# A change to a kernel

A Trainium2 kernel in Tile for eight cores. Each change is traced through the code before it is run; then its result is given, and at the end why.

## The inputs

From the reference program:

~~~python
D_MODEL = 2048
BATCH = 1
SEQ = 512
DEPTH = 1
HEAD_DIM = 64
A_HEADS = 8
A_WIDTH = A_HEADS * HEAD_DIM
DILATED_PAIRS = ((128, 1), (512, 4), (2048, 16))
B_WIDTH = 512
CONV_WIDTH = 31
C_Q_HEADS = 16
C_KV_HEADS = 2
C_WIDTH = C_Q_HEADS * HEAD_DIM
C_WINDOW = 128
MIX_WIDTH = A_WIDTH + B_WIDTH + C_WIDTH
IN_WIDTHS = (A_WIDTH, A_WIDTH, A_WIDTH,
             B_WIDTH, B_WIDTH,
             C_WIDTH, C_KV_HEADS * HEAD_DIM, C_KV_HEADS * HEAD_DIM)
IN_WIDTH = sum(IN_WIDTHS)
D_FF = -(-(8 * D_MODEL) // (3 * 256)) * 256
BLOCK = 128
EPS = 1e-6
kernel_name = "hybrid_dilated_conformer_swa_sink_block"
_drawn_inputs = setup_float32
def setup_float32(seed: int = 0) -> dict:
    key = jax.random.key(0)
    ks = jax.random.split(key, 17)
    f32 = jnp.float32
    nrm = lambda k, shp: jax.random.normal(k, shp, dtype=f32)
    return {
        "x": nrm(ks[0], (BATCH, SEQ, D_MODEL)),
        "norm1_g": 1.0 + 0.02 * nrm(ks[1], (DEPTH, D_MODEL)),
        "w_in": nrm(ks[2], (DEPTH, D_MODEL, IN_WIDTH)) * D_MODEL ** -0.5,
        "a_q_g": 1.0 + 0.02 * nrm(ks[3], (DEPTH, HEAD_DIM)),
        "a_k_g": 1.0 + 0.02 * nrm(ks[4], (DEPTH, HEAD_DIM)),
        "conv_w": nrm(ks[5], (DEPTH, CONV_WIDTH, B_WIDTH)) * CONV_WIDTH ** -0.5,
        "conv_b": 0.02 * nrm(ks[6], (DEPTH, B_WIDTH)),
        "conv_ln_g": 1.0 + 0.02 * nrm(ks[7], (DEPTH, B_WIDTH)),
        "conv_ln_b": 0.02 * nrm(ks[8], (DEPTH, B_WIDTH)),
        "c_q_g": 1.0 + 0.02 * nrm(ks[9], (DEPTH, HEAD_DIM)),
        "c_k_g": 1.0 + 0.02 * nrm(ks[10], (DEPTH, HEAD_DIM)),
        "c_sinks": 0.5 * nrm(ks[11], (DEPTH, C_Q_HEADS)),
        "w_out": nrm(ks[12], (DEPTH, MIX_WIDTH, D_MODEL)) * MIX_WIDTH ** -0.5,
        "norm2_g": 1.0 + 0.02 * nrm(ks[13], (DEPTH, D_MODEL)),
        "w_gate": nrm(ks[14], (DEPTH, D_MODEL, D_FF)) * D_MODEL ** -0.5,
        "w_up": nrm(ks[15], (DEPTH, D_MODEL, D_FF)) * D_MODEL ** -0.5,
        "w_down": nrm(ks[16], (DEPTH, D_FF, D_MODEL)) * D_FF ** -0.5,
    }
def setup_float32(seed=0):
    import zlib
    import numpy as np
    out = dict(_drawn_inputs(seed))
    spreads = {}
    factors = {'norm1_g': 6.191,
     'a_q_g': 8.0,
     'a_k_g': 8.0,
     'conv_b': 17.287,
     'conv_ln_g': 35.366,
     'conv_ln_b': 36.42,
     'c_q_g': 8.0,
     'c_k_g': 8.0,
     'c_sinks': 200.0,
     'norm2_g': 12.438}
    for name, (base, spread) in spreads.items():
        noise = np.random.default_rng([zlib.crc32(name.encode()), seed]).standard_normal(out[name].shape)
        drawn = base * np.exp(spread * noise) if base else spread * noise
        out[name] = __import__('jax').numpy.asarray(drawn.astype(out[name].dtype))
    for name, factor in factors.items():
        out[name] = (out[name] * factor).astype(out[name].dtype)
    return out
def setup_inputs():
    return {k: jnp.asarray(v).astype(jnp.bfloat16) for k, v in setup_float32(0).items()}
~~~

## The kernel

This version passes the check below. Lines that stand in the diff are not repeated here, as marked.

~~~python
# ... lines 1 to 9 stand in the diff
EPS = 1e-6
NEG = -1e30
GROUP = [list(range(8))]
ALL = ("core_a", "core_b", "hbm")
def input_shard_spec():
    return {
        "conv_w": (None, None, ALL),
        "conv_b": (None, ALL),
        "conv_ln_g": (None, ALL),
        "conv_ln_b": (None, ALL),
        "c_sinks": (None, ALL),
        "w_out": (None, None, ALL),
        "norm2_g": (None, ALL),
        "w_gate": (None, None, ALL),
        "w_up": (None, None, ALL),
        "w_down": (None, None, ALL),
    }
def _tables():
    i = np.arange(128)[:, None]
    j = np.arange(128)[None, :]
    ident = (i == j).astype(np.float32)
    ident2 = (i % 64 == np.arange(64)[None, :]).astype(np.float32)
    blk = (i // 64 == j // 64).astype(np.float32) / 64.0
    def mult(dist):
        m = ((dist >= 0) & (dist <= 128)).astype(np.float32)
        m += ((dist >= 0) & (dist % 4 == 0))
# ... lines 36 to 45 stand in the diff
    V, S, G, T = nc.vector, nc.scalar, nc.gpsimd, nc.tensor
    out = outs[0]
# ... lines 48 to 57 stand in the diff
    with cst as cp, main as mp, wk as wp, psp as pp, pst as pt:
        def bank():
# ... lines 60 to 71 stand in the diff
        xs = mp.tile([128, 4, 256], BF, name="xs")
        mixAB = mp.tile([128, 512], BF, name="mixAB")
        mixC = mp.tile([128, 512], BF, name="mixC")
        gAB = mp.tile([128, 8, 512], BF, name="gAB")
        gC = mp.tile([128, 8, 512], BF, name="gC")
        x1 = mp.tile([128, 2, 512], BF, name="x1")
        x1g = [mp.tile([128, 2, 256], BF, name=f"x1g{h}") for h in range(2)]
        gX = [mp.tile([128, 8, 512], BF, name=f"gX{h}") for h in range(2)]
        st1 = mp.tile([1, 1024], F32, name="st1")
        gst1 = mp.tile([8, 1024], F32, name="gst1")
        st2 = [mp.tile([1, 256], F32, name=f"st2{h}") for h in range(2)]
        gst2 = [mp.tile([8, 256], F32, name=f"gst2{h}") for h in range(2)]
        RB = mp.tile([128, 512], F32, name="RB")
        coll = tc.collective(
            replica_groups=GROUP,
# ... lines 87 to 93 stand in the diff
                sem_i[0] += 1
                inc = cc.remote_dma_broadcast_einops(dst, src, remote_sem=s, repeat=pattern)
                cc.wait_inc(s, inc, acquire=[dst])
# ... lines 97 to 381 stand in the diff
            gL = [lp.tile([128, 4, 256], BF, name=f"gL{h}") for h in range(2)]
            gO = [(gAB, gC)[r // 2][:, :, (r % 2) * 256:(r % 2) * 256 + 256] for r in range(4)]
# ... lines 384 to 393 stand in the diff
                sems=16,
            )
            with coll2 as cc:
                sem_i[0] = 0
                def bcast2(dst, src, pattern="R p f -> S p R f", sizes=None):
                    s = cc.sems[sem_i[0]]
                    sem_i[0] += 1
                    inc = cc.remote_dma_broadcast_einops(dst, src, remote_sem=s, repeat=pattern, sizes=sizes)
                    cc.wait_inc(s, inc, acquire=[dst])
# ... lines 403 to 411 stand in the diff
                    gx = gX[hf][:].rearrange("p r (m c) -> p (r m) c", m=2)
                    for i in range(6):
                        pg = bank()
                        pgv = pg[:].rearrange("p (t c) -> p t c", t=2)
                        at = wp.tile([128, 256], BF, name="at")
                        if i < 5:
                            for t in range(2):
                                for k in range(16):
                                    T.matmul(pgv[:, t, :], wgu[:, k, t * 768 + i * 128:t * 768 + (i + 1) * 128], gx[:, k, :], start=k == 0, stop=k == 15)
                            gu = wp.tile([128, 2, 256], BF, name="gu")
# ... lines 422 to 428 stand in the diff
                                T.matmul(pg[:, 0:256], wgu[:, k, 640:768], gx[:, k, :], start=k == 0, stop=k == 15)
                            gu = wp.tile([64, 2, 256], BF, name="gul")
                            V.tensor_tensor(gu[:, 0, :], pg[0:64, 0:256], Rh[0:64, :], A.mult)
# ... lines 432 to 438 stand in the diff
                    hf, r0 = rb // 2, (rb % 2) * 128
                    pd = bank()
                    n = 0
                    for i in range(5):
                        for r_ in range(8):
                            T.matmul(pd[:, 0:256], gA[hf][i][:, r_, r0:r0 + 128], wd[:, r_, i, :], start=n == 0, stop=False)
                            n += 1
                    for m in range(2):
                        T.matmul(pd[:, m * 128:(m + 1) * 128], x1[:, m, rb * 128:(rb + 1) * 128], ident, start=False, stop=False)
                    for a in range(4):
                        T.matmul(pd[:, 0:256], gL[hf][:, a, r0:r0 + 128], wdl[:, a, :], start=False, stop=a == 3)
                    ob = wp.tile([128, 256], BF, name="ob")
                    V.tensor_copy(ob[:], pd[:, 0:256])
                    bcast2(gO[rb], ob[:])
                    nc.sync.dma_start(out=out[0, rb * 128:(rb + 1) * 128, :].rearrange("p (r c) -> p r c", r=8), in_=gO[rb])
~~~

## The check

Each version is built for the chip and then run in the instruction-level simulator with its race detector on. The run must end, and the outputs must be finite and agree with the reference within bounds. A version can fail by a data race, a semaphore race, a deadlock, NaN or inf, wrong values, a read of memory that it has not written, or a refusal by the build. The simulator fills memory that was never written with NaN and refuses most reads of bytes that still belong to an earlier tile. Tile gives a tile its slot at its first write; tiles of one tag take their slots in the order in which the code first writes them, while other ready work may be reordered; a deadlock over slots is found when the kernel is built. The race detector takes semaphore waits and drains, with what follows from them, as order. Queue order serves between TensorE's matmuls and transposes, except in the row-tile case below; on another engine it does not order a compute instruction's write after an earlier compute instruction's read, whatever the distance. It also counts as data races, when nothing orders them, two engines on one PSUM bank and 32-partition quadrant, reads included; two matmuls from different row tiles of one tiling mode into one bank and quadrant; and two Pool instructions in which different Q7 cores both read or both write the same 16 partitions, the cores being counted from each operand's start partition. A wait on an engine's compute instruction covers its earlier compute instructions. Most reads of SBUF or PSUM bytes last written under another tensor's name are refused, padding included.

## Change 1, to the kernel above

~~~diff
--- before.py
+++ after.py
@@ -1,9 +1,11 @@
+import contextlib
 import numpy as np
 import ml_dtypes
 import concourse.bass as bass
 from concourse import mybir
 BF = mybir.dt.bfloat16
 F32 = mybir.dt.float32
+FR = mybir.dt.float32r
 A = mybir.AluOpType
 AF = mybir.ActivationFunctionType
 AX = mybir.AxisListType
@@ -36,10 +38,12 @@
         m += ((dist >= 0) & (dist % 16 == 0))
         return m
     mC = [np.where((128 * d + i - j >= 0) & (128 * d + i - j <= 127), 0.0, NEG) for d in (1, 0)]
-    mA = [np.where(mult(128 * d + i - j) > 0, 0.0, NEG) for d in (3, 2, 1, 0)]
-    nT = [mult(128 * d + j - i) for d in (0, 1, 2, 3)]
+    ms = [mult(128 * d + i - j) for d in (3, 2, 1, 0)]
+    ln = [np.where(m > 0, np.log(np.maximum(m, 1)), NEG).astype(np.float32) for m in ms]
+    hi = [m.astype(ml_dtypes.bfloat16).astype(np.float32) for m in ln]
+    lo = [np.where(m > 0, a - b, 0.0) for m, a, b in zip(ms, ln, hi)]
     t1 = np.concatenate([ident, ident2, blk], 1)
-    t2 = np.concatenate(mC + mA + nT, 1)
+    t2 = np.concatenate(mC + hi + lo, 1)
     return t1.astype(ml_dtypes.bfloat16), t2.astype(ml_dtypes.bfloat16)
 def kernel(tc, ins, outs):
     nc = tc.nc
@@ -48,10 +52,12 @@
     t1np, t2np = _tables()
     t1d = nc.inline_tensor(t1np, name="tab1")
     t2d = nc.inline_tensor(t2np, name="tab2")
+    dep_info = mybir.DependencyInfo(mybir.DependencyClass.Sync, mybir.DependencyReason.DATA)
+    def after(a, b):
+        tc.add_manual_dep(a.ins, b.ins.name, dep_info)
     cst = tc.sbuf_pool(name="cst", bufs=1)
     main = tc.sbuf_pool(name="main", bufs=1)
     wk = tc.sbuf_pool(name="wk", bufs=3)
-    import contextlib
     stack = contextlib.ExitStack()
     psp = tc.psum_pool(name="psp", bufs=6)
     pst = tc.psum_pool(name="pst", bufs=2)
@@ -60,12 +66,16 @@
             return pp.tile([128, 512], F32, name="bank", tag="bank")
         def bankb():
             return pt.tile([128, 1024], BF, name="bankb", tag="bankb")
+        LNEXP, SILU = "natural_log_exp_and_others", "silu_and_others"
+        act_order = tc.manual_schedule(engines={mybir.EngineType.Activation})
         t1 = cp.tile([128, 320], BF, name="t1")
         ident, ident2, blk = t1[:, 0:128], t1[:, 128:192], t1[:, 192:320]
+        identr = cp.tile([128, 128], FR, name="identr")
         ones = cp.tile([128, 128], BF, name="ones")
-        onesf = cp.tile([8, 128], F32, name="onesf")
-        vec = cp.tile([128, 24], F32, name="vec")
-        ckg = cp.tile([128, 2, 64], BF, name="ckg")
+        onesf = cp.tile([128, 128], F32, name="onesf")
+        g1 = cp.tile([128, 16], F32, name="g1")
+        vec = cp.tile([128, 8], F32, name="vec")
+        ckg = cp.tile([128, 64], BF, name="ckg")
         sink = cp.tile([128, 2], BF, name="sink")
         wo = mp.tile([128, 2, 8, 256], BF, name="wo")
         wgu = mp.tile([128, 16, 1408], BF, name="wgu")
@@ -87,7 +97,7 @@
             shared_outs=[gAB[:], gC[:], gst1[:], gX[0][:], gX[1][:], gst2[0][:], gst2[1][:]],
             sems=10,
         )
-        with tc.sbuf_pool(name="early", bufs=1) as ep, coll as cc:
+        with tc.sbuf_pool(name="early", bufs=1) as ep, coll as cc, act_order:
             sem_i = [0]
             def bcast(dst, src, pattern="R p f -> S p R f"):
                 s = cc.sems[sem_i[0]]
@@ -97,285 +107,319 @@
             hT = ep.tile([128, 16, 512], BF, name="hT")
             w = ep.tile([128, 16, 576], BF, name="w")
             t2 = ep.tile([128, 1280], BF, name="t2")
-            mskC, mskA, nT = t2[:, 0:256], t2[:, 256:768], t2[:, 768:1280]
+            mskC, mskH, mskL = t2[:, 0:256], t2[:, 256:768], t2[:, 768:1280]
+            g1s = ep.tile([16, 128], BF, name="g1s")
             stg = ep.tile([32, 128], BF, name="stg")
             cw = ep.tile([32, 64], BF, name="cw")
             w2 = ep.tile([128, 16], F32, name="w2")
             Wd = ep.tile([128, 16, 64], BF, name="Wd")
             hp = ep.tile([128, 544], BF, name="hp")
             ss = ep.tile([128, 4], F32, name="ss")
-            rstd = ep.tile([128, 4], F32, name="rstd")
-            qA = ep.tile([64, 512], BF, name="qA")
-            kA = ep.tile([64, 512], BF, name="kA")
-            qC = ep.tile([128, 512], BF, name="qC")
-            kC = ep.tile([128, 512], BF, name="kC")
-            vA = ep.tile([128, 4, 128], BF, name="vA")
-            vC = ep.tile([128, 4, 128], BF, name="vC")
-            ckn = ep.tile([128, 4, 2, 64], BF, name="ckn")
+            msx = ep.tile([128, 4], F32, name="msx")
+            e2x = ep.tile([128, 4], F32, name="e2x")
+            rs = ep.tile([128, 4], F32, name="rs")
+            dgR = ep.tile([128, 4, 128], F32, name="dgR")
+            dgE = ep.tile([128, 4, 128], BF, name="dgE")
+            RSB = ep.tile([128, 512], F32, name="RSB")
+            qA = ep.tile([64, 512], FR, name="qA")
+            kA = ep.tile([64, 512], FR, name="kA")
+            qC = ep.tile([128, 512], FR, name="qC")
+            kC = ep.tile([128, 512], FR, name="kC")
+            vA = ep.tile([128, 4, 64], BF, name="vA")
+            vC = ep.tile([128, 4, 64], BF, name="vC")
+            ckn = ep.tile([128, 4, 2, 64], FR, name="ckn")
+            px = stack.enter_context(tc.sbuf_pool(name="px", bufs=1))
+            x = px.tile([128, 4, 2048], BF, name="x")
+            S.dma_start(out=g1s[:], in_=ins["norm1_g"][0].rearrange("(k p) -> k p", p=128))
+            S.dma_start(out=t1[:], in_=t1d[:, :])
             V.memset(stg[:], 0.0)
             V.memset(cw[:], 0.0)
             V.memset(ones[:], 1.0)
             V.memset(onesf[:], 1.0)
             V.memset(hp[:], 0.0)
-            V.memset(vA[:], 1.0)
-            V.memset(vC[:], 1.0)
-            px = stack.enter_context(tc.sbuf_pool(name="px", bufs=1))
-            x = px.tile([128, 4, 2048], BF, name="x")
+            pid = nc.sync.partition_id()
+            kv = nc.sync.snap(pid // 4)
             xv = ins["x"][0]
-            for rb in range(4):
-                nc.sync.dma_start(out=x[:, rb, :], in_=xv[rb * 128:(rb + 1) * 128, :])
-            S.dma_start(out=t1[:], in_=t1d[:, :])
-            S.dma_start(out=stg[0:16, :], in_=ins["norm1_g"][0].rearrange("(k p) -> k p", p=128))
-            S.dma_start(out=cw[0:31, :], in_=ins["conv_w"][0])
-            S.dma_start(out=stg[16:18, :], in_=ins["norm2_g"][0].rearrange("(k p) -> k p", p=128))
-            for row, c0, nm in ((18, 0, "a_q_g"), (18, 64, "a_k_g"), (19, 0, "c_q_g"), (19, 64, "c_q_g"),
-                                (20, 0, "conv_b"), (21, 0, "conv_ln_g"), (22, 0, "conv_ln_b")):
-                S.dma_start(out=stg[row:row + 1, c0:c0 + 64], in_=ins[nm][0:1, :])
-            for d in range(2):
-                S.dma_start(out=ckg[:, d, :], in_=ins["c_k_g"][0:1, :].to_broadcast([128, 64]))
-            S.dma_start(out=sink[:], in_=ins["c_sinks"][0:1, :].to_broadcast([128, 2]))
-            S.dma_start(out=t2[:], in_=t2d[:, :])
-            pid = nc.sync.partition_id()
+            xr = xv.rearrange("(r p) c -> p r c", p=128)
             wi = ins["w_in"][0].rearrange("(k p) c -> p k c", p=128)
-            kv = nc.sync.snap(pid >> 2) if False else nc.sync.snap(pid // 4)
-            segs = [(0, 1536 + pid * 64, 64), (64, 2048 + pid * 64, 64), (128, 2560 + pid * 128, 128),
-                    (384, 3584 + kv * 64, 64), (320, 3712 + kv * 64, 64), (256, 1024 + pid * 64, 64),
-                    (448, pid * 64, 64), (512, 512 + pid * 64, 64)]
-            for c0, off, n in segs:
-                nc.sync.dma_start(out=w[:, :, c0:c0 + n], in_=wi[:, :, bass.ds(off, n)])
-            nc.sync.dma_start(out=xs[:], in_=xv.rearrange("(r p) c -> p r c", p=128)[:, :, bass.ds(pid * 256, 256)])
+            def load_w(c0, off, n, k0=0, k1=16):
+                nc.sync.dma_start(out=w[:, k0:k1, c0:c0 + n], in_=wi[:, k0:k1, bass.ds(off, n)])
+            for c in range(4):
+                nc.sync.dma_start(out=x[:, :, c * 512:c * 512 + 512], in_=xr[:, :, c * 512:c * 512 + 512])
+                if c % 2:
+                    load_w(0, 1536 + pid * 64, 64, c * 4 - 4, c * 4 + 4)
+                    load_w(64, 2048 + pid * 64, 64, c * 4 - 4, c * 4 + 4)
+            G.dma_start(out=cw[0:31, :], in_=ins["conv_w"][0])
+            G.dma_start(out=stg[0:2, :], in_=ins["norm2_g"][0].rearrange("(k p) -> k p", p=128))
+            for row, c0, nm in ((2, 0, "a_q_g"), (2, 64, "a_k_g"), (3, 0, "c_q_g"), (3, 64, "c_q_g"),
+                                (4, 0, "conv_b"), (5, 0, "conv_ln_g"), (6, 0, "conv_ln_b")):
+                G.dma_start(out=stg[row:row + 1, c0:c0 + 64], in_=ins[nm][0:1, :])
+            G.dma_start(out=ckg[:], in_=ins["c_k_g"][0:1, :].to_broadcast([128, 64]))
+            G.dma_start(out=sink[:], in_=ins["c_sinks"][0:1, :].to_broadcast([128, 2]))
+            load_w(128, 2560 + pid * 128, 128)
+            load_w(256, 1024 + pid * 64, 64)
+            load_w(320, 3712 + kv * 64, 64)
+            load_w(384, 3584 + kv * 64, 64)
+            nc.sync.dma_start(out=t2[:], in_=t2d[:, :])
+            load_w(448, pid * 64, 64)
+            load_w(512, 512 + pid * 64, 64)
+            nc.sync.dma_start(out=xs[:], in_=xr[:, :, bass.ds(pid * 256, 256)])
             wov = ins["w_out"][0]
+            nc.sync.dma_start(out=wo[:, 1, :, :], in_=wov[1024:2048, :].rearrange("(r p) c -> p r c", p=128))
             nc.sync.dma_start(out=wo[0:64, 0, :, :], in_=wov[0:512, :].rearrange("(r p) c -> p r c", p=64))
             nc.sync.dma_start(out=wo[64:128, 0, :, :], in_=wov[512:1024, :].rearrange("(r p) c -> p r c", p=64))
-            nc.sync.dma_start(out=wo[:, 1, :, :], in_=wov[1024:2048, :].rearrange("(r p) c -> p r c", p=128))
             wgv = ins["w_gate"][0].rearrange("(k p) c -> p k c", p=128)
             wuv = ins["w_up"][0].rearrange("(k p) c -> p k c", p=128)
+            for kc in range(2):
+                k8 = slice(kc * 8, kc * 8 + 8)
+                nc.sync.dma_start(out=wgu[:, k8, 0:256], in_=wgv[:, k8, 0:256])
+                nc.sync.dma_start(out=wgu[:, k8, 768:1024], in_=wuv[:, k8, 0:256])
+            gu2 = []
             for kc in range(4):
                 k4 = slice(kc * 4, kc * 4 + 4)
-                nc.sync.dma_start(out=wgu[:, k4, 0:704], in_=wgv[:, k4, :])
-                nc.sync.dma_start(out=wgu[:, k4, 768:1408], in_=wuv[:, k4, 0:640])
-            nc.sync.dma_start(out=wgu[:, :, 704:768], in_=wuv[:, :, 640:704])
+                gu2.append(nc.sync.dma_start(out=wgu[:, k4, 256:704], in_=wgv[:, k4, 256:704]))
+                gu2.append(nc.sync.dma_start(out=wgu[:, k4, 1024:1408], in_=wuv[:, k4, 256:640]))
+            gu2.append(nc.sync.dma_start(out=wgu[:, :, 704:768], in_=wuv[:, :, 640:704]))
+            pace = [0]
+            def paced(inst):
+                if pace[0] < len(gu2):
+                    after(gu2[pace[0]], inst)
+                    pace[0] += 1
+            S.preload_act_table_set(LNEXP)
+            pv = bankb()
+            T.transpose(pv[:, 0:16], g1s[:, :], ident[0:16, 0:16])
+            V.tensor_copy(g1[:], pv[:, 0:16])
+            ug = bank()
+            for c in range(4):
+                for j in range(2):
+                    pb = bankb()
+                    for i in range(2):
+                        k = c * 4 + j * 2 + i
+                        for rb in range(4):
+                            T.transpose(pb[:, i * 512 + rb * 128:i * 512 + (rb + 1) * 128], x[:, rb, k * 128:(k + 1) * 128], ident)
+                    for i in range(2):
+                        k = c * 4 + j * 2 + i
+                        if i == 0:
+                            V.tensor_scalar(hT[:, k, :], pb[:, 0:512], g1[:, k:k + 1], None, A.mult)
+                        else:
+                            S.activation(hT[:, k, :], pb[:, 512:1024], AF.Copy, scale=g1[:, k:k + 1])
+                if c % 2:
+                    for k in range(c * 4 - 4, c * 4 + 4):
+                        T.matmul(ug[:], w[:, k, 0:128], hT[:, k, :], start=k == 0, stop=k == 15)
+            junk = px.tile([128, 2048], BF, name="junk")
+            junk2 = px.tile([128, 2048], BF, name="junk2")
+            for rb in range(2):
+                S.activation(junk[:], x[:, rb, :], AF.Square, accum_out=ss[:, rb:rb + 1])
+                V.scalar_tensor_tensor(junk2[:], x[:, rb + 2, :], 1.0, x[:, rb + 2, :], A.mult, A.mult, accum_out=ss[:, rb + 2:rb + 3])
+            V.tensor_scalar(msx[:], ss[:], 1.0 / 2048, EPS, A.mult, A.add)
+            S.activation(rs[:], msx[:], AF.Ln)
+            S.activation(rs[:], rs[:], AF.Exp, scale=-0.5)
+            idb = ident.unsqueeze(1).to_broadcast([128, 4, 128])
+            V.tensor_tensor(dgR[:], idb, rs[:].unsqueeze(2).to_broadcast([128, 4, 128]), A.mult)
+            V.tensor_scalar(e2x[:], msx[:], EPS, None, A.mult)
+            rsb = bank()
+            T.matmul(rsb[:], onesf[:], dgR[:].rearrange("p a b -> p (a b)"), start=True, stop=True)
+            S.copy(RSB[:], rsb[:])
+            stack.close()
+            wa = stack.enter_context(tc.sbuf_pool(name="wa", bufs=2, reuse_waits="tile"))
+            S.preload_act_table_set(SILU)
+            ugs = wa.tile([128, 512], F32, name="ugs", bufs=1)
+            V.tensor_tensor(ugs[:], ug[:], RSB[:], A.mult)
+            th = wa.tile([64, 512], BF, name="th", bufs=1)
+            S.activation(th[:], ugs[64:128, :], AF.Tanh, scale=0.5)
+            V.scalar_tensor_tensor(hp[0:64, 30:542], th[:], 1.0, ugs[0:64, :], A.add, A.mult)
+            V.tensor_copy(hp[64:128, 0:543], hp[0:64, 1:544])
+            V.tensor_tensor(dgE[:], idb, e2x[:].unsqueeze(2).to_broadcast([128, 4, 128]), A.mult)
+            S.preload_act_table_set(LNEXP)
             pv = bankb()
             T.transpose(pv[:, 0:32], stg[:, :], ident[0:32, 0:32])
-            V.tensor_copy(vec[:], pv[:, 0:24])
+            V.tensor_copy(vec[:], pv[:, 0:8])
             T.transpose(pv[0:64, 32:64], cw[:, :], ident[0:32, 0:32])
             V.tensor_scalar(w2[0:64, :], pv[0:64, 32:64:2], 0.5, None, A.mult)
             V.tensor_scalar(w2[64:128, :], pv[0:64, 33:64:2], 0.5, None, A.mult)
             V.tensor_tensor(Wd[:], ident2.unsqueeze(1).to_broadcast([128, 16, 64]),
                             w2[:].unsqueeze(2).to_broadcast([128, 16, 64]), A.mult)
-            qs = cp.tile([128, 1], F32, name="qs")
-            V.tensor_scalar(qs[0:64, :], vec[0:64, 18:19], 0.125, None, A.mult)
-            cqs = cp.tile([128, 1], F32, name="cqs")
-            V.tensor_scalar(cqs[:], vec[:, 19:20], 0.125, None, A.mult)
-            for rb in range(4):
-                junk = px.tile([128, 2048], BF, name="junk")
-                S.activation(junk[:], x[:, rb, :], AF.Square, accum_out=ss[:, rb:rb + 1])
-                lnx = wp.tile([128, 1], F32, name="lnx")
-                V.tensor_scalar(lnx[:], ss[:, rb:rb + 1], 1.0 / 2048, EPS, A.mult, A.add)
-                S.activation(lnx[:], lnx[:], AF.Ln)
-                S.activation(rstd[:, rb:rb + 1], lnx[:], AF.Exp, scale=-0.5)
-                V.tensor_scalar(x[:, rb, :], x[:, rb, :], rstd[:, rb:rb + 1], None, A.mult)
-                for hf in range(2):
-                    pb = bankb()
-                    for k in range(8):
-                        T.transpose(pb[:, k * 128:(k + 1) * 128], x[:, rb, (hf * 8 + k) * 128:(hf * 8 + k + 1) * 128], ident)
-                    dst = hT[:, hf * 8:hf * 8 + 8, rb * 128:(rb + 1) * 128]
-                    srcv = pb[:].rearrange("p (k r) -> p k r", k=8)
-                    if hf == 0:
-                        V.tensor_copy(dst, srcv)
-                    else:
-                        S.copy(dst, srcv)
-            stack.close()
-            wa = stack.enter_context(tc.sbuf_pool(name="wa", bufs=2, reuse_waits="tile"))
-            def scale_w(c0, c1):
-                for k in range(16):
-                    V.tensor_scalar(w[:, k, c0:c1], w[:, k, c0:c1], vec[:, k:k + 1], None, A.mult)
+            qs = cp.tile([128, 2], F32, name="qs")
+            V.tensor_scalar(qs[:], vec[:, 2:4], 0.125, None, A.mult)
+            V.tensor_copy(identr[:], ident)
+            skf = cp.tile([128, 2], F32, name="skf")
+            V.tensor_copy(skf[:], sink[:])
+            nsk = cp.tile([128, 2], F32, name="nsk")
+            V.tensor_scalar(nsk[:], sink[:], -1.0, None, A.mult)
             def proj(c0):
                 ps = bank()
                 for k in range(16):
                     T.matmul(ps[:], w[:, k, c0:c0 + 128], hT[:, k, :], start=k == 0, stop=k == 15)
                 return ps
-            scale_w(0, 128)
-            ps = proj(0)
-            th = wa.tile([64, 512], BF, name="th", bufs=1)
-            S.activation(th[:], ps[64:128, :], AF.Tanh, scale=0.5)
-            V.scalar_tensor_tensor(hp[0:64, 30:542], th[:], 1.0, ps[0:64, :], A.add, A.mult)
-            V.tensor_copy(hp[64:128, 0:543], hp[0:64, 1:544])
+            def norm_stat(ps):
+                sq = wa.tile([128, 512], BF, name="sq")
+                S.activation(sq[:], ps[:], AF.Square)
+                mp_ = bank()
+                T.matmul(mp_[:], ones[:], dgE[:].rearrange("p a b -> p (a b)"), start=True, stop=False)
+                T.matmul(mp_[:], blk, sq[:], start=False, stop=True)
+                r = wa.tile([128, 512], F32, name="qr")
+                S.activation(r[:], mp_[:], AF.Ln)
+                S.activation(r[:], r[:], AF.Exp, scale=-0.5)
+                return r
+            ps = proj(128)
+            r = norm_stat(ps)
+            V.scalar_tensor_tensor(qC[:], ps[:], qs[:, 1:2], r[:], A.mult, A.mult)
+            kss = ep.tile([128, 4], F32, name="kss")
+            prs = []
+            for h2 in range(2):
+                pr = bank()
+                prv = pr[:, 0:384].rearrange("p (b c) -> p b c", b=2)
+                prs.append(prv)
+                for b in range(2):
+                    rb = h2 * 2 + b
+                    for k in range(16):
+                        T.matmul(prv[:, b, :], hT[:, k, rb * 128:(rb + 1) * 128], w[:, k, 256:448], start=k == 0, stop=k == 15)
+                for b in range(2):
+                    rb = h2 * 2 + b
+                    ks = wa.tile([128, 64], BF, name="ks")
+                    S.activation(ks[:], prv[:, b, 128:192], AF.Square, accum_out=kss[:, rb:rb + 1])
+                    V.tensor_scalar(vC[:, rb, :], prv[:, b, 64:128], rs[:, rb:rb + 1], None, A.mult)
+                kh = kss[:, h2 * 2:h2 * 2 + 2]
+                V.scalar_tensor_tensor(kh, kh, 1.0 / 64, e2x[:, h2 * 2:h2 * 2 + 2], A.mult, A.add)
+                S.activation(kh, kh, AF.Ln)
+                S.activation(kh, kh, AF.Exp, scale=-0.5)
+                for b in range(2):
+                    rb = h2 * 2 + b
+                    V.scalar_tensor_tensor(ckn[:, rb, :, :], prv[:, b, 128:192].unsqueeze(1).to_broadcast([128, 2, 64]), kss[:, rb:rb + 1],
+                                           ckg[:].unsqueeze(1).to_broadcast([128, 2, 64]), A.mult, A.mult)
+                kp = bank()
+                for b in range(2):
+                    T.matmul(kp[:, b * 128:(b + 1) * 128], ckn[:, h2 * 2 + b, :, :].rearrange("p a b -> p (a b)"), identr[:], start=True, stop=True)
+                S.copy(kC[:, h2 * 256:h2 * 256 + 256], kp[:, 0:256])
+                for b in range(2):
+                    rb = h2 * 2 + b
+                    V.tensor_scalar(vA[:, rb, :], prv[:, b, 0:64], rs[:, rb:rb + 1], None, A.mult)
+            def softmax_T(sp, H, nk, hasmax, tag):
+                nkb = nk // 128
+                spv = sp[:, 0:H * nk].rearrange("p (h c) -> p h c", h=H)
+                negM = wa.tile([128, H], F32, name="negM" + tag)
+                V.tensor_reduce(negM[:], spv, AX.X, A.max, negate=True)
+                if hasmax:
+                    V.tensor_tensor(negM[:], negM[:], nsk[:], A.min)
+                    es = wa.tile([128, H], F32, name="es")
+                    V.tensor_tensor(es[:], negM[:], skf[:], A.add)
+                P = wa.tile([128, H, nk], BF, name="P" + tag, padded_shape=[128, H, 512 // H])
+                den = wa.tile([128, H], F32, name="den" + tag)
+                for h in range(H):
+                    S.activation(P[:, h, :], spv[:, h, :], AF.Exp, bias=negM[:, h:h + 1], accum_out=den[:, h:h + 1])
+                if hasmax:
+                    S.activation(es[:], es[:], AF.Exp)
+                    V.tensor_tensor(den[:], den[:], es[:], A.add)
+                V.reciprocal(den[:], den[:])
+                dg = wa.tile([128, H, 128], BF, name="dg" + tag)
+                V.tensor_tensor(dg[:], ident.unsqueeze(1).to_broadcast([128, H, 128]), den[:].unsqueeze(2).to_broadcast([128, H, 128]), A.mult)
+                tp = bank()
+                for kb in range(nkb):
+                    for h in range(H):
+                        o = (kb * H + h) * 128
+                        T.matmul(tp[:, o:o + 128], P[:, h, kb * 128:(kb + 1) * 128], dg[:, h, :], start=True, stop=True)
+                pT = wa.tile([128, 512], BF, name="pT" + tag)
+                n = nkb * H * 128
+                return pT, tp, n
+            def attC(qb, op):
+                k0 = max(qb - 1, 0)
+                nk = (qb + 1 - k0) * 128
+                sp = bank()
+                for h in range(2):
+                    T.matmul(sp[:, h * nk:(h + 1) * nk], qC[h * 64:h * 64 + 64, qb * 128:(qb + 1) * 128], kC[h * 64:h * 64 + 64, k0 * 128:k0 * 128 + nk],
+                             start=h == 0, stop=False, skip_group_check=True)
+                for h in range(2):
+                    T.matmul(sp[:, h * nk:(h + 1) * nk], ident, mskC[:, 256 - nk:256], start=False, stop=h == 1, skip_group_check=True)
+                pT, tp, n = softmax_T(sp, 2, nk, True, "C")
+                paced(V.tensor_copy(pT[:, 0:n], tp[:, 0:n]))
+                c = (qb % 2) * 256
+                for kb in range(nk // 128):
+                    T.matmul(op[0:64, c:c + 256], vC[:, k0 + kb, :], pT[:, kb * 256:kb * 256 + 256], start=kb == 0, stop=kb == nk // 128 - 1)
+            for hf in range(2):
+                op = bank()
+                for u in range(2):
+                    attC(hf * 2 + u, op)
+                opv = op[0:64, :].rearrange("p (b h c) -> p h b c", b=2, h=2)
+                for h in range(2):
+                    V.tensor_copy(mixC[h * 64:h * 64 + 64, hf * 256:hf * 256 + 256].rearrange("p (b c) -> p b c", b=2), opv[:, h])
+                bcast(gC[:, :, hf * 256:hf * 256 + 256], mixC[:, hf * 256:hf * 256 + 256])
             yp = bank()
             for i in range(16):
                 T.matmul(yp[0:64, :], Wd[:, i, :], hp[:, 2 * i:2 * i + 512], start=i == 0, stop=i == 15)
             y = ep.tile([64, 512], BF, name="y")
             ysq = ep.tile([64, 512], BF, name="ysq")
-            V.tensor_scalar(y[:], yp[0:64, :], vec[0:64, 20:21], None, A.add)
+            V.tensor_scalar(y[:], yp[0:64, :], vec[0:64, 4:5], None, A.add)
             V.tensor_tensor(ysq[:], y[:], y[:], A.mult)
             for j, t in enumerate((y, ysq)):
                 sp = bank()
                 T.matmul(sp[0:1, :], ones[0:64, 0:1], t[:], start=True, stop=True)
-                S.copy(st1[:, j * 512:(j + 1) * 512], sp[0:1, :])
+                V.tensor_copy(st1[:, j * 512:(j + 1) * 512], sp[0:1, :])
             bcast(gst1[:], st1[:], "R p f -> S (R p) f")
-            def norm_stat(ps):
-                sq = wa.tile([128, 512], BF, name="sq")
-                S.activation(sq[:], ps[:], AF.Square)
-                mp_ = bank()
-                T.matmul(mp_[:], blk, sq[:], start=True, stop=True)
-                r = wa.tile([128, 512], F32, name="qr")
-                V.tensor_scalar(r[:], mp_[:], EPS, None, A.add)
-                S.activation(r[:], r[:], AF.Ln)
-                S.activation(r[:], r[:], AF.Exp, scale=-0.5)
-                return r
-            scale_w(128, 448)
-            ps = proj(128)
-            r = norm_stat(ps)
-            V.scalar_tensor_tensor(qC[:], ps[:], cqs[:], r[:], A.mult, A.mult)
-            for h2 in range(2):
-                pr = bank()
-                prv = pr[:, 0:384].rearrange("p (b c) -> p b c", b=2)
-                for b in range(2):
-                    rb = h2 * 2 + b
-                    for k in range(16):
-                        T.matmul(prv[:, b, :], hT[:, k, rb * 128:(rb + 1) * 128], w[:, k, 256:448], start=k == 0, stop=k == 15)
-                V.tensor_copy(vA[:, h2 * 2:h2 * 2 + 2, 0:64], prv[:, :, 0:64])
-                V.tensor_copy(vC[:, h2 * 2:h2 * 2 + 2, 0:64], prv[:, :, 64:128])
-                ks = wa.tile([128, 2, 64], F32, name="ks")
-                S.activation(ks[:], prv[:, :, 128:192], AF.Square)
-                kss = wa.tile([128, 2], F32, name="kss")
-                V.tensor_reduce(kss[:], ks[:], AX.X, A.add)
-                V.tensor_scalar(kss[:], kss[:], 1.0 / 64, EPS, A.mult, A.add)
-                S.activation(kss[:], kss[:], AF.Ln)
-                S.activation(kss[:], kss[:], AF.Exp, scale=-0.5)
-                for b in range(2):
-                    rb = h2 * 2 + b
-                    for d in range(2):
-                        V.scalar_tensor_tensor(ckn[:, rb, d, :], prv[:, b, 128:192], kss[:, b:b + 1], ckg[:, d, :], A.mult, A.mult)
-            pb = bankb()
-            for rb in range(4):
-                T.transpose(pb[:, rb * 128:(rb + 1) * 128], ckn[:, rb, :, :].rearrange("p a b -> p (a b)"), ident)
-            S.copy(kC[:], pb[:, 0:512])
-            def attend(q, k, vv, po, hf, dil, dst, head):
-                negM = wa.tile([128, 2], F32, name="negM")
-                mm = wa.tile([128, 2, 512], BF, name="mm")
-                nb = []
-                for u in range(2):
-                    qb = hf * 2 + u
-                    k0 = 0 if dil else max(qb - 1, 0)
-                    nk = (qb + 1 - k0) * 128
-                    msk = mskA[:, (3 - qb) * 128:512] if dil else mskC[:, 256 - nk:256]
-                    sp = bank()
-                    T.matmul(sp[:, 0:nk], q[po:po + 64, qb * 128:(qb + 1) * 128], k[po:po + 64, k0 * 128:k0 * 128 + nk], start=True, stop=False)
-                    T.matmul(sp[:, 0:nk], ident, msk, start=False, stop=True)
-                    V.tensor_reduce(negM[:, u:u + 1], sp[:, 0:nk], AX.X, A.max, negate=True)
-                    nb.append((qb, k0, nk, msk))
-                if not dil:
-                    nsk = wa.tile([128, 1], F32, name="nsk")
-                    V.tensor_scalar(nsk[:], sink[:, head:head + 1], -1.0, None, A.mult)
-                    V.tensor_scalar(negM[:], negM[:], nsk[:], None, A.min)
-                nmb = wa.tile([128, 2], BF, name="nmb")
-                V.tensor_copy(nmb[:], negM[:])
-                nmf = wa.tile([128, 2], F32, name="nmf")
-                V.tensor_copy(nmf[:], nmb[:])
-                for u, (qb, k0, nk, msk) in enumerate(nb):
-                    V.tensor_scalar(mm[:, u, 0:nk], msk, nmf[:, u:u + 1], None, A.add)
-                op = bank()
-                if not dil:
-                    es = wa.tile([128, 2], F32, name="es")
-                    V.tensor_scalar(es[:], nmf[:], sink[:, head:head + 1], None, A.add)
-                    zt = wa.tile([128, 2, 128], BF, name="zt")
-                    V.memset(zt[:, :, 0:64], 0.0)
-                    S.activation(zt[:, :, 64:128], es[:].unsqueeze(2).to_broadcast([128, 2, 64]), AF.Exp)
-                kbs = sorted({kb for (_, k0, nk, _) in nb for kb in range(k0, k0 + nk // 128)})
-                first = True
-                groups, cur, w_ = [], [], 0
-                for kb in kbs:
-                    qbs = [u for u, (qb, k0, nk, _) in enumerate(nb) if k0 <= kb <= qb]
-                    wd_ = 128 * len(qbs)
-                    if w_ + wd_ > 512:
-                        groups.append(cur)
-                        cur, w_ = [], 0
-                    cur.append((kb, qbs, w_, wd_))
-                    w_ += wd_
-                groups.append(cur)
-                for grp in groups:
-                    sp = bank()
-                    tot = grp[-1][2] + grp[-1][3]
-                    st = True
-                    for kb, qbs, off, wd_ in grp:
-                        q0 = nb[qbs[0]][0] * 128
-                        T.matmul(sp[:, off:off + wd_], k[po:po + 64, kb * 128:(kb + 1) * 128], q[po:po + 64, q0:q0 + wd_],
-                                 start=st, stop=False, skip_group_check=True)
-                        st = False
-                    for kb, qbs, off, wd_ in grp:
-                        for jn, u in enumerate(qbs):
-                            k0 = nb[u][1]
-                            T.matmul(sp[:, off + jn * 128:off + jn * 128 + 128], mm[:, u, (kb - k0) * 128:(kb - k0 + 1) * 128], ident,
-                                     start=False, stop=True, skip_group_check=True)
-                    pT = wa.tile([128, 512], BF, name="pT")
-                    S.activation(pT[:, 0:tot], sp[:, 0:tot], AF.Exp)
-                    if dil:
-                        for kb, qbs, off, wd_ in grp:
-                            d0 = nb[qbs[0]][0] - kb
-                            V.tensor_tensor(pT[:, off:off + wd_], pT[:, off:off + wd_], nT[:, d0 * 128:d0 * 128 + wd_], A.mult)
-                    for kb, qbs, off, wd_ in grp:
-                        T.matmul(op[:, qbs[0] * 128:qbs[0] * 128 + wd_], vv[:, kb, :], pT[:, off:off + wd_],
-                                 start=first, stop=False, skip_group_check=True)
-                        first = False
-                if not dil:
-                    for u in range(2):
-                        T.matmul(op[:, u * 128:(u + 1) * 128], zt[:, u, :], ident, start=False, stop=True, skip_group_check=True)
-                rc = wa.tile([64, 256], F32, name="rc")
-                S.activation(rc[:], op[64:128, 0:256], AF.Ln)
-                S.activation(rc[:], rc[:], AF.Exp, scale=-1.0)
-                V.tensor_tensor(dst, op[0:64, 0:256], rc[:], A.mult)
-            for hf in range(2):
-                for h in range(2):
-                    attend(qC, kC, vC, h * 64, hf, False, mixC[h * 64:h * 64 + 64, hf * 256:hf * 256 + 256], h)
-                bcast(gC[:, :, hf * 256:hf * 256 + 256], mixC[:, hf * 256:hf * 256 + 256])
+            psA = proj(448)
+            r = norm_stat(psA)
+            V.scalar_tensor_tensor(qA[:], psA[0:64, :], qs[0:64, 0:1], r[0:64, :], A.mult, A.mult)
+            V.scalar_tensor_tensor(kA[:], psA[64:128, :], vec[64:128, 2:3], r[64:128, :], A.mult, A.mult)
             mu = bank()
-            T.matmul(mu[0:64, :], onesf[:, 0:64], gst1[:, 0:512], start=True, stop=True)
+            T.matmul(mu[0:64, :], onesf[0:8, 0:64], gst1[:, 0:512], start=True, stop=True)
             e2 = bank()
-            T.matmul(e2[0:64, :], onesf[:, 0:64], gst1[:, 512:1024], start=True, stop=True)
-            mus = wa.tile([64, 512], F32, name="mus")
+            T.matmul(e2[0:64, :], onesf[0:8, 0:64], gst1[:, 512:1024], start=True, stop=True)
+            mus = wa.tile([64, 512], F32, name="mus", bufs=1)
             V.tensor_scalar(mus[:], mu[0:64, :], 1.0 / 512, None, A.mult)
-            mu2 = wa.tile([64, 512], F32, name="mu2")
-            V.tensor_tensor(mu2[:], mus[:], mus[:], A.mult)
-            var = wa.tile([64, 512], F32, name="var")
-            V.scalar_tensor_tensor(var[:], e2[0:64, :], 1.0 / 512, mu2[:], A.mult, A.subtract)
+            var = wa.tile([64, 512], F32, name="var", bufs=1)
+            V.tensor_tensor(var[:], mus[:], mus[:], A.mult)
+            V.scalar_tensor_tensor(var[:], e2[0:64, :], 1.0 / 512, var[:], A.mult, A.subtract)
             V.tensor_scalar(var[:], var[:], 0.0, EPS, A.max, A.add)
             S.activation(var[:], var[:], AF.Ln)
             S.activation(var[:], var[:], AF.Exp, scale=-0.5)
-            yc = wa.tile([64, 512], F32, name="yc")
-            V.tensor_tensor(yc[:], y[:], mus[:], A.subtract)
-            V.tensor_tensor(yc[:], yc[:], var[:], A.mult)
-            scale_w(448, 576)
-            ps = proj(448)
-            r = norm_stat(ps)
-            V.scalar_tensor_tensor(qA[:], ps[0:64, :], qs[0:64, :], r[0:64, :], A.mult, A.mult)
-            V.scalar_tensor_tensor(kA[:], ps[64:128, :], vec[64:128, 18:19], r[64:128, :], A.mult, A.mult)
+            V.tensor_tensor(mus[:], y[:], mus[:], A.subtract)
+            V.tensor_tensor(mus[:], mus[:], var[:], A.mult)
+            S.preload_act_table_set(SILU)
+            S.activation(mixAB[64:128, :], mus[:], AF.Silu, scale=vec[0:64, 5:6], bias=vec[0:64, 6:7])
+            S.preload_act_table_set(LNEXP)
+            bcast(gAB[64:128, :, :], mixAB[64:128, :])
+            def attA(qb, op):
+                nk = (qb + 1) * 128
+                sp = bank()
+                T.matmul(sp[:, 0:nk], qA[:, qb * 128:(qb + 1) * 128], kA[:, 0:nk], start=True, stop=False)
+                T.matmul(sp[:, 0:nk], ident, mskH[:, 512 - nk:512], start=False, stop=False)
+                T.matmul(sp[:, 0:nk], ident, mskL[:, 512 - nk:512], start=False, stop=True)
+                pT, tp, n = softmax_T(sp, 1, nk, False, "A")
+                paced(V.tensor_copy(pT[:, 0:n], tp[:, 0:n]))
+                c = (qb % 2) * 128
+                for kb in range(qb + 1):
+                    T.matmul(op[0:64, c:c + 128], vA[:, kb, :], pT[:, kb * 128:kb * 128 + 128], start=kb == 0, stop=kb == qb)
             for hf in range(2):
-                attend(qA, kA, vA, 0, hf, True, mixAB[0:64, hf * 256:hf * 256 + 256], 0)
-                if hf == 0:
-                    S.activation(mixAB[64:128, :], yc[:], AF.Silu, scale=vec[0:64, 21:22], bias=vec[0:64, 22:23])
-                    bcast(gAB[64:128, :, :], mixAB[64:128, :])
+                op = bank()
+                for u in range(2):
+                    attA(hf * 2 + u, op)
+                paced(V.tensor_copy(mixAB[0:64, hf * 256:hf * 256 + 256], op[0:64, 0:256]))
                 bcast(gAB[0:64, :, hf * 256:hf * 256 + 256], mixAB[0:64, hf * 256:hf * 256 + 256])
             stack.close()
             for hf in range(2):
                 c0 = hf * 256
+                po = bank()
+                n = 0
+                for t, src in ((1, gC), (0, gAB)):
+                    for m in range(2):
+                        pm = po[:, m * 256:(m + 1) * 256]
+                        for k in range(8):
+                            T.matmul(pm, wo[:, t, k, m * 128:(m + 1) * 128], src[:, k, c0:c0 + 256], start=n == 0, stop=False, skip_group_check=True)
+                            n += 1
+                        if t == 1:
+                            for b in range(2):
+                                T.matmul(pm[:, b * 128:(b + 1) * 128], xs[:, hf * 2 + b, m * 128:(m + 1) * 128], ident, start=False, stop=False, skip_group_check=True)
                 sps = bank()
                 for m in range(2):
-                    po_ = bank()
-                    n = 0
-                    for t, src in ((1, gC), (0, gAB)):
-                        for k in range(8):
-                            T.matmul(po_[:, 0:256], wo[:, t, k, m * 128:(m + 1) * 128], src[:, k, c0:c0 + 256], start=n == 0, stop=False)
-                            n += 1
-                    for b in range(2):
-                        T.matmul(po_[:, b * 128:(b + 1) * 128], xs[:, hf * 2 + b, m * 128:(m + 1) * 128], ident, start=False, stop=b == 1)
-                    S.activation(x1g[hf][:, m, :], po_[:, 0:256], AF.Copy, scale=vec[:, 16 + m:17 + m])
-                    V.tensor_copy(x1[:, m, c0:c0 + 256], po_[:, 0:256])
+                    pm = po[:, m * 256:(m + 1) * 256]
+                    S.activation(x1g[hf][:, m, :], pm, AF.Copy, scale=vec[:, m:m + 1])
+                    V.tensor_copy(x1[:, m, c0:c0 + 256], pm)
+                bcast(gX[hf][:], x1g[hf][:].rearrange("p m r -> p (m r)"))
+                for m in range(2):
+                    pm = po[:, m * 256:(m + 1) * 256]
                     sq1 = wp.tile([128, 256], BF, name="sq1")
-                    S.activation(sq1[:], po_[:, 0:256], AF.Square)
+                    S.activation(sq1[:], pm, AF.Square)
                     T.matmul(sps[0:1, 0:256], ones[:, 0:1], sq1[:], start=m == 0, stop=m == 1)
                 V.tensor_copy(st2[hf][:], sps[0:1, 0:256])
-                bcast(gX[hf][:], x1g[hf][:].rearrange("p m r -> p (m r)"))
                 bcast(gst2[hf][:], st2[hf][:], "R p f -> S (R p) f")
         with tc.sbuf_pool(name="late", bufs=1, reuse_waits="tile") as lp:
             gA = [[lp.tile([128, 8, 256], BF, name=f"gA{h}{i}") for i in range(5)] for h in range(2)]
@@ -384,10 +428,12 @@
             wd = lp.tile([128, 8, 5, 256], BF, name="wd")
             wdl = lp.tile([128, 4, 256], BF, name="wdl")
             wdv = ins["w_down"][0].rearrange("(r f) c -> r f c", r=8)
+            wds = []
             for r in range(8):
-                nc.sync.dma_start(out=wd[:, r, :, :], in_=wdv[r, 0:640, :].rearrange("(i p) c -> p i c", p=128))
+                wds.append(nc.sync.dma_start(out=wd[:, r, :, :], in_=wdv[r, 0:640, :].rearrange("(i p) c -> p i c", p=128)))
+            wdls = []
             for r in range(8):
-                nc.sync.dma_start(out=wdl[r * 16:r * 16 + 16, :, :], in_=wdv[r, 640:704, :].rearrange("(p a) c -> p a c", a=4))
+                wdls.append(nc.sync.dma_start(out=wdl[r * 16:r * 16 + 16, :, :], in_=wdv[r, 640:704, :].rearrange("(p a) c -> p a c", a=4)))
             coll2 = tc.collective(
                 replica_groups=GROUP,
                 shared_outs=[t[:] for g in gA for t in g] + [t[:] for t in gL] + [gAB[:], gC[:]],
@@ -403,9 +449,10 @@
                 for hf in range(2):
                     c0 = hf * 256
                     rs = bank()
-                    T.matmul(rs[:, 0:256], onesf[:], gst2[hf][:], start=True, stop=True)
+                    T.matmul(rs[:, 0:256], onesf[0:8, :], gst2[hf][:], start=True, stop=True)
                     rt = wp.tile([128, 256], F32, name="rt")
                     V.tensor_scalar(rt[:], rs[:, 0:256], 1.0 / 2048, EPS, A.mult, A.add)
+                    S.preload_act_table_set(LNEXP)
                     S.activation(rt[:], rt[:], AF.Ln)
                     S.activation(RB[:, c0:c0 + 256], rt[:], AF.Exp, scale=-0.5)
                     Rh = RB[:, c0:c0 + 256]
@@ -422,7 +469,11 @@
                             V.tensor_tensor(gu[:], pgv, Rh.unsqueeze(1).to_broadcast([128, 2, 256]), A.mult)
                             sg = wp.tile([128, 256], BF, name="sg")
                             S.activation(sg[:], gu[:, 0, :], AF.Silu)
-                            V.tensor_tensor(at[:], sg[:], gu[:, 1, :], A.mult)
+                            done = V.tensor_tensor(at[:], sg[:], gu[:, 1, :], A.mult)
+                            t_ = hf * 6 + i
+                            if t_ < 8:
+                                after(wds[t_], done)
+                                after(wdls[t_], done)
                             bcast2(gA[hf][i][:], at[:])
                         else:
                             for k in range(16):
@@ -432,7 +483,10 @@
                             V.tensor_tensor(gu[:, 1, :], pg[64:128, 0:256], Rh[64:128, :], A.mult)
                             sg = wp.tile([64, 256], BF, name="sgl")
                             S.activation(sg[:], gu[:, 0, :], AF.Silu)
-                            V.tensor_tensor(at[0:64, :], sg[:], gu[:, 1, :], A.mult)
+                            done = V.tensor_tensor(at[0:64, :], sg[:], gu[:, 1, :], A.mult)
+                            if hf == 0:
+                                after(wds[5], done)
+                                after(wdls[5], done)
                             bcast2(gL[hf][:], at[0:64, :],
                                    "R (q a) f -> S (R q) a f", {"a": 4})
                 for rb in range(4):
~~~

### Trace

1. Hunks in order.
- Imports: `contextlib` moves up, `FR = float32r` is added.
- `_tables`: log multiplicity is split into `hi` and `lo`; t2 becomes mC 256 + hi 512 + lo 512 = 1280 columns, as before.
- Kernel head: `after` adds manual dependencies.
- Constants: `identr`, `onesf` [128,128], `g1`, `vec` 8 wide, `ckg` [128,64]; Activation gets `manual_schedule`.
- - Early part: FR operands; x is loaded in column chunks; small loads move to `G`; `hT` holds x·g without rstd; rstd moves to `RSB`, `rs` and `e2x`; softmax is normalised in the transposing matmul; conv is reordered; `gu2` loads are paced.
- Output projection: one bank `po` for both m.
- Late part: `onesf[0:8]`, a table preload, and `after` on `wds` and `wdls`.

2. Tables. Does `zip(ms, ln, hi)` bind correctly? m is the multiplicity, a its log and b the bf16 head, so lo = log − hi where m>0 and 0 elsewhere. `mskH[:, 512 - nk:512]` at qb=0 takes the last block, d=0; at qb=3 it takes all of d=3..0. The values are right.

3. Vector rows. `stg[0:2]` holds norm2_g, row 2 a_q_g | a_k_g, row 3 c_q_g twice, and rows 4 to 6 the conv vectors. Readers: `vec[:, m:m + 1]`, `vec[64:128, 2:3]`, `qs[0:64, 0:1]`, `qs[:, 1:2]`, `vec[0:64, 4:5]`, then 5 and 6. All match. `stg` and `cw` are fully memset before their partial loads, so the transposes read written bytes.

4. Late rstd. The unscaled projection is u = q/rs. Then q·rsqrt(mean q² + EPS) = u·rsqrt(mean u² + EPS·msx), and `e2x` is msx·EPS. `ones` against `dgE` gives e2x[n] on every row, started over all 512 columns, and `blk` accumulates onto it. For keys, `kh = kss/64 + e2x` is the same formula. vA and vC are scaled by `rs`, and the GLU input by `RSB`. The algebra holds.

5. Space while px lives, in bytes per partition, tiles rounded to 32.
- main: wo 8192, wgu 45056, xs 2048, mixes 2048, gAB and gC 16384, x1 2048, x1g 2048, gX 16384, st1 and gst1 8192, st2 and gst2 4096, RB 2048. Total 108544.
- cst: about 2272.
- wk: (at 512, gu 1024, sg 512, gul 1024, sgl 512, rt 1024, sq1 512, ob 512) × 3 = 16896.
- early: hT 16384, w 18432, t2 2560, stagings 640, w2 64, Wd 2048, hp 1088, four statistics 128, dgR 2048, dgE 1024, RSB 2048, q/k 8192, vA and vC 1024, ckn 2048, kss 32, y and ysq 2048. Total 59808.
- px: x 16384, two junk tiles 8192. Total 24576.
The sum is 212096 against 208 KiB = 212992, on the usable figure that the Trainium skill calls approximate. It fits by less than 900 bytes. The later wa comes to about 23.6 KB, below px.

6. PSUM slots: six banks. In `attC`, `op` takes its slot only at its first matmul, after sp and tp, so at most op, sp and tp are live per block, plus the next block's sp. `ug` is live until `ugs`, with only rsb after it. In the output part po and sps are two per half. No cycle over slots appears.

7. Pacing. `after(gu2[0], copy)` makes a weight load depend on an attention copy. Does that copy need the load? Attention reads w, t2 and hT, never wgu; the first reader of wgu is in the late part. There are ten calls to `paced` and 9 loads, so every load gets an edge. `wds` edges: hf 0 gives indices 0..4 and 5, hf 1 gives 6 and 7; wd is first read after both halves. No cycle in the printed lines.

8. Scores in `attC`:
`T.matmul(sp[:, h * nk:(h + 1) * nk], qC[h * 64:h * 64 + 64, ...], kC[h * 64:h * 64 + 64, ...], start=h == 0, ...)`.
By hand at qb=0: k0=0, nk=128. h=0 contracts partitions 0..63 and writes sp columns 0..127; h=1 contracts partitions 64..127 and writes columns 128..255. At qb=1 to 3, nk=256 and the two write 0..255 and 256..511. In every trip sp is one [128,512] F32 tile, a single 2 KiB bank, and both matmuls write all 128 partitions, so all four quadrants.

9. Are these different row tiles? The row position comes from where the operands start in SBUF, per the Trainium skill's TensorE page: 0 for h=0 and 64 for h=1, with the same 64-row shape. That is one tiling mode and two row tiles. Disjoint columns do not help: the Trainium skill's PSUM page says different row tiles may not access one bank at the same time, that such pairs into one bank and quadrant raise the collision error, and that software must order them.

10. What orders h=0 before h=1? They are adjacent on the TensorE queue, with no instruction between. No `after` names them, and no data leads from one to the other. Between these two TensorE matmuls on one tile Tile relies on queue order only, and the check excludes queue order across row tiles of one tiling mode in one bank and quadrant. The removed `attend` took `sp = bank()` for each head and query block, so the heads sat in separate banks. Here `start=h == 0` also makes the second head rely on bits cleared by the first. The finding stands: an unordered pair in one bank and quadrant, four times per core.

11. The other shared banks. The mask matmuls have K=128, the full-array mode, so they are not a second row tile of the 64-row mode. In `softmax_T`, P and dg have 128 partitions for both heads. `op[0:64, ...]` contracts 128 rows with one column position. The second `start` at c=256 clears bits only after the first group has ended, and its data stays. `kp`, `prv` and `po` use K=128 throughout. In `attA` the score uses rows 0..63 only, once per bank. `mu` and `e2` have a bank each.

12. Operand legality. FR meets FR in `ckn`·`identr`, qC·kC and qA·kA; F32 meets F32 in `onesf`·`dgR`. `ugs[0:64]` and `th` both start at partition 0. `scalar_tensor_tensor` on psA and r has one PSUM input. Nothing here is refused by a printed rule.

13. Weighing. The values, the space, the slots and the pacing close. The two head matmuls of step 8 meet on every schedule, since no edge can be drawn between them from the printed lines, and the first attention block of windowed attention already has the pair. The forecast is a race report on PSUM at `sp` in `attC`. The remaining doubt is a build refusal over the narrow space or the manual Activation order, which would come sooner.

Verdict before the run: it fails with a data race (chance of passing: 12 in 100).

### Result

The version failed with a data race.

~~~text
concourse.bass_interp.WorkerRaceCondition: Worker process crashed during simulation: 1 (exit code 1), 2 (exit code 1), 3 (exit code 1), 4 (exit code 1), 5 (exit code 1), 6 (exit code 1), 7 (exit code 1), 8 (exit code 1)
Worker 1 raised bass_rust.PsumBankConflict: PSUM bank conflict (core 0): PE WRITE(bank_501) and the earlier PE WRITE(bank_501) both use PSUM bank 3, partitions 0-31, and nothing orders them: the earlier instruction is PE instruction #335 and engine PE is only synchronized with PE instructions through #333. PSUM collision: two Tensor Engine matmuls from different row tiles (stationary operands at SBUF partitions 0 and 64, tiling mode 64x128) write the same PSUM bank quadrant (partitions 0-127 and 0-127) without ordering. The PE array runs different row tiles of one tiling mode concurrently; on  [cut]
Prior Instruction I-502 :  PE Matmult out=[dt.float32@bank_501_set:[[512, 128], [1, 128]]] in=[dt.float32r@kC_163_set:[[512, 64], [1, 128]], dt.float32r@qC_162_set:[[512, 64], [1, 128]]] start_tensor_calc=True stop_tensor_calc=False tile_size=(64, 128) tile_position=(0, 0)  update:S[PE_88]+=2 layer=timed_kernel
Current Instruction I-503 :  PE Matmult out=[dt.float32@bank_501_set+128:[[512, 128], [1, 128]]] in=[dt.float32r@kC_163_set+32768:[[512, 64], [1, 128]], dt.float32r@qC_162_set+32768:[[512, 64], [1, 128]]] start_tensor_calc=False stop_tensor_calc=False tile_size=(64, 128) tile_position=(64, 0)  layer=timed_kernel
Prior Instruction Traceback:
File "kernel.py", line 341, in kernel
attC(hf * 2 + u, op)
File "kernel.py", line 329, in attC
T.matmul(sp[:, h * nk:(h + 1) * nk], qC[h * 64:h * 64 + 64, qb * 128:(qb + 1) * 128], kC[h * 64:h * 64 + 64, k0 * 128:k0 * 128 + nk],
~~~

## Trying a fix

Steps 8 to 10 found it: I-502 and I-503 are the two head matmuls of `attC`, stationary operands at partitions 0 and 64 in tiling mode 64x128, both in bank_501. Each head needs its own bank, and `softmax_T` must take one score view per head.

~~~diff
--- before.py
+++ after.py
@@ -295,9 +295,9 @@
                     rb = h2 * 2 + b
                     V.tensor_scalar(vA[:, rb, :], prv[:, b, 0:64], rs[:, rb:rb + 1], None, A.mult)
-            def softmax_T(sp, H, nk, hasmax, tag):
+            def softmax_T(sps, H, nk, hasmax, tag):
                 nkb = nk // 128
-                spv = sp[:, 0:H * nk].rearrange("p (h c) -> p h c", h=H)
                 negM = wa.tile([128, H], F32, name="negM" + tag)
-                V.tensor_reduce(negM[:], spv, AX.X, A.max, negate=True)
+                for h in range(H):
+                    V.tensor_reduce(negM[:, h:h + 1], sps[h], AX.X, A.max, negate=True)
                 if hasmax:
                     V.tensor_tensor(negM[:], negM[:], nsk[:], A.min)
@@ -307,5 +307,5 @@
                 den = wa.tile([128, H], F32, name="den" + tag)
                 for h in range(H):
-                    S.activation(P[:, h, :], spv[:, h, :], AF.Exp, bias=negM[:, h:h + 1], accum_out=den[:, h:h + 1])
+                    S.activation(P[:, h, :], sps[h], AF.Exp, bias=negM[:, h:h + 1], accum_out=den[:, h:h + 1])
                 if hasmax:
                     S.activation(es[:], es[:], AF.Exp)
@@ -325,11 +325,12 @@
                 k0 = max(qb - 1, 0)
                 nk = (qb + 1 - k0) * 128
-                sp = bank()
+                sps = []
                 for h in range(2):
-                    T.matmul(sp[:, h * nk:(h + 1) * nk], qC[h * 64:h * 64 + 64, qb * 128:(qb + 1) * 128], kC[h * 64:h * 64 + 64, k0 * 128:k0 * 128 + nk],
-                             start=h == 0, stop=False, skip_group_check=True)
-                for h in range(2):
-                    T.matmul(sp[:, h * nk:(h + 1) * nk], ident, mskC[:, 256 - nk:256], start=False, stop=h == 1, skip_group_check=True)
-                pT, tp, n = softmax_T(sp, 2, nk, True, "C")
+                    sp = bank()
+                    T.matmul(sp[:, 0:nk], qC[h * 64:h * 64 + 64, qb * 128:(qb + 1) * 128], kC[h * 64:h * 64 + 64, k0 * 128:k0 * 128 + nk],
+                             start=True, stop=False)
+                    T.matmul(sp[:, 0:nk], ident, mskC[:, 256 - nk:256], start=False, stop=True)
+                    sps.append(sp[:, 0:nk])
+                pT, tp, n = softmax_T(sps, 2, nk, True, "C")
                 paced(V.tensor_copy(pT[:, 0:n], tp[:, 0:n]))
                 c = (qb % 2) * 256
@@ -384,5 +385,5 @@
                 T.matmul(sp[:, 0:nk], ident, mskH[:, 512 - nk:512], start=False, stop=False)
                 T.matmul(sp[:, 0:nk], ident, mskL[:, 512 - nk:512], start=False, stop=True)
-                pT, tp, n = softmax_T(sp, 1, nk, False, "A")
+                pT, tp, n = softmax_T([sp[:, 0:nk]], 1, nk, False, "A")
                 paced(V.tensor_copy(pT[:, 0:n], tp[:, 0:n]))
                 c = (qb % 2) * 128
~~~

Two live tiles never share a bank, so the row tiles at 0 and 64 no longer meet; a reused bank is ordered through its readers. At most two score tiles, `tp` and `op` are live in a block, four of six slots, and SBUF is unchanged. The main risk is a later fault that the stop at I-503 hid, in the rest of attention, the pacing or the late part. Chance of passing: 72 in 100.

The patched version passed the check.

The patched version passed, which confirms that no second fault was hidden for the check; it was not run on a chip. The patch cures the fault and gives up the shared score bank and the single reduction over both heads. "Each head needs its own bank" says too much: an order that holds across the row tiles, or one start partition for both heads, would also do. The printed code shows no other place to mend.

## Why change 1 failed

The deciding rule is in the check and in the Trainium skill's PSUM page: queue order does not hold between two row tiles of one tiling mode in one bank and quadrant, and disjoint columns do not help. The removed `attend` also started at `po` 0 or 64, but each head took its own `sp = bank()`.

A chip would be harmed: that page reports error 1004 for such writes of at least 4 columns.

The trace in hindsight. Steps 8 to 10 decided it, and the run of the patched version bears them out. Recounted: 212096 bytes in step 5, ten `paced` calls against 9 loads in step 7, four query blocks in step 10. The doubt in step 13 about a build refusal is settled, since the failing version was built and simulated up to the race. The slots of step 6 were settled at that build, and again for the patched version, which holds one more score tile in each `attC` block. The manual edges of step 7 and the values argued in steps 2 to 4 went to the end only in the patched version, which ended within the bounds.

To carry over. When a rewrite merges per-head PSUM tiles into one, check the SBUF start partition of each matmul's operands: K=64 slices at 0 and 64 are different row tiles, and where the matmuls are in one tiling mode and their outputs share a 32-partition quadrant they need separate banks or an order other than the queue's.
